# A change to a kernel

A Trainium2 kernel in raw Bass. Each change is traced through the code before it is run; then its result is given, and at the end why.

## The inputs

From the reference program:

~~~python
D_MODEL = 1024
BATCH = 1
SEQ = 256
DEPTH = 1
SSD_HEADS = 16
SSD_HEAD_DIM = 64
SSD_INNER = SSD_HEADS * SSD_HEAD_DIM
SSD_GROUPS = 2
SSD_STATE = 128
SSD_CONV = 4
SSD_CHUNK = 128
CONV_CH = SSD_INNER + 2 * SSD_GROUPS * SSD_STATE
SB_HEADS = 8
SB_HEAD_DIM = 64
SB_INNER = SB_HEADS * SB_HEAD_DIM
SB_BLOCK = 128
N_BRANCH = 2
MEM_LEN = 256
XA_HEADS = 4
XA_HEAD_DIM = 128
XA_INNER = XA_HEADS * XA_HEAD_DIM
N_EXPERTS = 32
TOP_K = 4
D_FF = D_MODEL
SWIGLU_LIMIT = 7.0
SWIGLU_ALPHA = 1.702
MOE_BLOCK = 256
EPS = 1e-6
SPLIT_Z = SSD_INNER
SPLIT_XBC = SPLIT_Z + CONV_CH
SPLIT_DT = SPLIT_XBC + SSD_HEADS
SPLIT_Q = SPLIT_DT + SB_INNER
SPLIT_K = SPLIT_Q + SB_INNER
SPLIT_V = SPLIT_K + SB_INNER
N_IN = SPLIT_V + N_BRANCH * D_MODEL
kernel_name = "hybrid_ssd_stickbreak_moe_block"
~~~

The reference program's inputs, by name, type and shape:

~~~text
x: float32 [1, 256, 1024]
mem: float32 [1, 256, 1024]
g_mix: float32 [1, 1024]
w_in: float32 [1, 1024, 6160]
conv_w: float32 [1, 4, 1536]
conv_b: float32 [1, 1536]
dt_bias: float32 [1, 16]
a_log: float32 [1, 16]
d_skip: float32 [1, 16]
g_ssd: float32 [1, 1024]
w_ssd_out: float32 [1, 1024, 1024]
w_sb_out: float32 [1, 512, 1024]
w_out: float32 [1, 1024, 1024]
g_xattn: float32 [1, 1024]
g_mem: float32 [1, 1024]
w_xq: float32 [1, 1024, 512]
w_xkv: float32 [1, 1024, 1024]
w_xo: float32 [1, 512, 1024]
g_moe: float32 [1, 1024]
w_router: float32 [1, 1024, 32]
b_router: float32 [1, 32]
w_gu: float32 [1, 32, 1024, 2048]
b_gu: float32 [1, 32, 2048]
w_down: float32 [1, 32, 1024, 1024]
b_down: float32 [1, 32, 1024]
g_final: float32 [1024]
~~~

## The kernel

This version passes the check below. Parts that the changes do not touch are left out, as marked.

~~~python
from contextlib import ExitStack
import numpy as np
import concourse.bass as bass
from concourse import mybir
F32 = mybir.dt.float32
F32R = mybir.dt.float32r
BF16 = mybir.dt.bfloat16
U32 = mybir.dt.uint32
I32 = mybir.dt.int32
ALU = mybir.AluOpType
ACT = mybir.ActivationFunctionType
AX = mybir.AxisListType
P = 128
D = 1024
T = 256
TB = T // P
KD = D // P
EPS = 1e-6
H_SSD, PD, NST, GRP = 16, 64, 128, 2
CONV = 4
NCB = (D + 2 * GRP * NST) // P
# ... lines 22 to 24 left out
NE, TOPK, FF = 32, 4, 1024
LIM, ALPHA = 7.0, 1.702
# ... lines 27 to 33 left out
CH = 2048
SW = 512
SLOTS = 64
GE = 4
BODY = 8
NIT = NE // BODY
NPASS = T // SLOTS
GROUPS = NPASS * NE // GE
TABW = (GROUPS + 1) * GE
PAIRS = 8
GU_PR = KD // 2
EXP_PR = GU_PR + FF // P // 4
# ... lines 46 to 61 left out
FIRST = {}
for _n, _s in enumerate(STRIPES):
    FIRST.setdefault(_s[0], _n)
CHUNKS = [(n, c) for n, st in enumerate(STRIPES) for c in range(st[3] // 4)]
# ... lines 66 to 68 left out
FRONT_CH = len(CHUNKS)
EMPTIED = sorted(range(len(STRIPES)), key=lambda n: CHUNK_AT[(n, STRIPES[n][3] // 4 - 1)])
def emptied(n):
    if STRIPES[n][0] == "xbc":
        return "conv", 4 * (n + 1)
    before = EMPTIED[:EMPTIED.index(n) + 1]
# ... lines 75 to 101 left out
    return (HALF_SLOT + 2 * (m % SPLIT)) // 2
KV_SMALL, GATES_XN = RING // 2, RING // 2 + 1
PAIR_ORDER = [1, X_SLOT // 2, KV_SMALL, halves_pair(FRONT_CH - 3), 0, GATES_XN,
              halves_pair(FRONT_CH - 2), halves_pair(FRONT_CH - 1)]
STEP_PR = BODY * EXP_PR
# ... lines 107 to 112 stand in the diff
    return 16 * ((m - 1 - PAIRS) // PAIRS + 2)
TR_X, TR_Y, TR_MEM, TR_MERGED, TR_H1, TR_H2 = range(6)
NORMED = [1, 3, 5, 7]
WARM = (18, 8)
XLO = {TR_MERGED: (2, 4)}
# ... lines 118 to 120 left out
ROW_CW = 4 * KD
ROW_CB = ROW_CW + CONV * NCB
ROWS = ROW_CB + NCB
def build(nc, x, mem, g_mix, w_in, conv_w, conv_b, dt_bias, a_log, d_skip, g_ssd, w_ssd_out,
# ... lines 125 to 129 left out
    with ctx:
        def sb(name, shape, dt=F32):
            return ctx.enter_context(nc.sbuf_tensor(name, shape, dt))
        def sem(name):
            return ctx.enter_context(nc.semaphore(name))
# ... lines 135 to 141 left out
        nT = sb("nT", [P, KD, T])
# ... lines 143 to 164 left out
        spare = sb("spare", [P, 2, CH])
        pcol = sb("pcol", [P, ROWS])
        ident = sb("ident", [P, P])
# ... lines 168 to 176 left out
        wr = sb("wr", [P, KD, NE])
# ... lines 178 to 182 left out
        lg = sb("lg", [P, TB, NE])
# ... lines 184 to 233 left out
        rankx, gatex = (junk_t[:, i * TB * TABW:(i + 1) * TB * TABW].rearrange("p (b e) -> p b e", b=TB)
# ... lines 235 to 238 left out
        xgT = [xs[:].rearrange("p b d -> p (b d)").rearrange("p (k s) -> p k s", k=KD),
               nT]
        gl = xbuf[:, 0:512]
        ul = xbuf[:, 512:1024]
        sg = xbuf[:, 1024:1536]
        actv = xbuf[:, 1536:2048]
        actT = xbuf[:, 2048:2560].rearrange("p (c s) -> p c s", c=4)
        yb = xbuf[:, 2560:3072]
        onehot = scr[:, 0, :].rearrange("p (b e s) -> p b e s", b=TB, e=GE)
        gatehot = scr[:, 1:3, :].rearrange("p b (e u s) -> p b e u s", e=GE, u=2)
        oh4 = scr[:, 2, 0:TB * TOPK * NE].rearrange("p (b j e) -> p b j e", b=TB, j=TOPK)
        ohg = xbuf[:, 2048:2048 + TB * TOPK * NE].rearrange("p (b j e) -> p b j e", b=TB, j=TOPK)
        hotT = scr[:, 3, 2 * P:4 * P].rearrange("p (b t) -> p b t", b=TB)
# ... lines 252 to 258 left out
        def pair_at(m, first):
            if first and m == PAIRS:
                return None, spare[:, :, :]
            n = m if first and m < PAIRS else (m - 1) % PAIRS
            q = PAIR_ORDER[n]
            return n, ({KV_SMALL: kv_small, GATES_XN: gates_xn}[q][:, :, :] if q >= RING // 2
                       else ring[:, 2 * q:2 * q + 2, :])
        ps = ctx.enter_context(nc.psum_tensor("ps", [P, 8, 512], F32))
# ... lines 267 to 269 left out
        pair_full = [sem(f"pair_full{i}") for i in range(PAIRS)]
        chunk_used = sem("chunk_used")
# ... lines 272 to 295 left out
        sb_lg, sb_exp, sb_log, sb_sp, sb_acc, sb_min, sb_w, sb_wm, sb_o, sb_out = map(
            sem, ("sb_lg", "sb_exp", "sb_log", "sb_sp", "sb_acc", "sb_min", "sb_w", "sb_wm", "sb_o", "sb_out"))
        xa_lg, xa_max, xa_exp, xa_prob, xa_tr, xa_trout, xa_o, xa_oout, xa_olo = map(
            sem, ("xa_lg", "xa_max", "xa_exp", "xa_prob", "xa_tr", "xa_trout", "xa_o", "xa_oout", "xa_olo"))
        xo_half, h2_added, h2_act, h2_dve, wr_ready = map(
            sem, ("xo_half", "h2_added", "h2_act", "h2_dve", "wr_ready"))
        rt_done, rt_max, rt_exp, rt_mask, rk_done, rk_ready, gt_out = map(
            sem, ("rt_done", "rt_max", "rt_exp", "rt_mask", "rk_done", "rk_ready", "gt_out"))
        hot_ready, gathered, gather_out = sem("hot_ready"), sem("gathered"), sem("gather_out")
        gl_ready, gu_read, sg_ready, act_ready = map(
            sem, ("gl_ready", "gu_read", "sg_ready", "act_ready"))
        ht_done, ht_out, at_done, at_out, yb_ready, comb_done, y_done, yb_last, up_ready, \
            gatehot_made, sel_ready = map(
            sem, ("ht_done", "ht_out", "at_done", "at_out", "yb_ready", "comb_done", "y_done",
                  "yb_last", "up_ready", "gatehot_made",
# ... lines 311 to 317 stand in the diff
            for k in tiles:
                eng.wait_ge(hi_ready, hi_count(m, k))
                c = slice(k * SW, (k + 1) * SW)
                ops.tensor_tensor(w_lo[:, m % SPLIT, c], ring_slot(m)[:, c], w_hi[:, m % SPLIT, c],
                                  ALU.subtract).then_inc(lo_ready[name], 1)
        def overflow_cond(eng):
            eng.wait_ge(rk_ready, 2)
            return eng.value_load(cnt_i[0:1, 0:1], min_val=0, max_val=T) > SLOTS
        @block.sync
        def _(sp_):
            sp_.dma_start(h[:], x[0].rearrange("(b p) d -> p b d", p=P)).then_inc(x_in, 16)
            for row, vec, n in ((ROW_MIX, g_mix, KD), (ROW_XATTN, g_xattn, KD), (ROW_MEM, g_mem, KD),
                                (ROW_SSD, g_ssd, KD), (ROW_CB, conv_b, NCB)):
                sp_.dma_start(prow[row:row + n, :], vec[0].rearrange("(k p) -> k p", p=P)).then_inc(prm_in, 16)
            sp_.dma_start(prow[ROW_CW:ROW_CB, :],
                          conv_w[0].rearrange("j (k p) -> (j k) p", p=P)).then_inc(prm_in, 16)
            for m, (n, c) in enumerate(CHUNKS):
# ... lines 335 to 338 left out
                src = mats[mat][c * 4 * P:(c + 1) * 4 * P, col:col + SW]
                sp_.dma_start(ring_slot(m).rearrange("p (k n) -> p k n", k=4),
                              src.rearrange("(k p) n -> p k n", p=P)).then_inc(slot_full[slot(m)], 16)
                if m == RING_SPLIT - 1:
                    sp_.dma_start(w_dt[:], w_in[0, :, COL_DT:COL_Q].rearrange("(k p) n -> p k n", p=P)
                                  ).then_inc(dtw_in, 16)
                    for i, vec in enumerate((dt_bias, a_log, d_skip)):
                        sp_.dma_start(head_rows[:, i, :], vec[0].partition_broadcast(P)).then_inc(dtw_in, 16)
                if m == RING_SPLIT + 1:
                    sp_.dma_start(wr[:].rearrange("p (c k) n -> p c k n", k=2),
                                  w_router[0].rearrange("(c p k) n -> p c k n", p=P, k=2)).then_inc(late_in, 16)
                    sp_.dma_start(gmoe[:].rearrange("p (c k) -> p c k", k=2),
                                  g_moe[0].rearrange("(c p k) -> p c k", p=P, k=2)).then_inc(late_in, 16)
                    sp_.dma_start(brt[:], b_router[0].partition_broadcast(P)).then_inc(late_in, 16)
                if m == CHUNK_AT[(FIRST["gate"] + 3, 1)]:
                    sp_.wait_ge(ydiag, 8)
# ... lines 355 to 363 stand in the diff
                    sp_.dma_start(bdn, b_down[0]).then_inc(moe_in, 16)
                if m == CHUNK_AT[(FIRST["xq"], 0)]:
                    sp_.wait_ge(chunk_used, products_done(FIRST["sb_out"] + 2))
                    sp_.dma_start(gfin, g_final.partition_broadcast(P)).then_inc(gf_in, 16)
            def first_free(q):
                if PAIR_ORDER[q] in (0, 1):
                    eng, count = lo_count(FRONT_CH - 1 if PAIR_ORDER[q] == 0 else LAST_RAW + 1)
                    sp_.wait_ge(lo_ready[eng], count)
                elif PAIR_ORDER[q] == X_SLOT // 2:
                    eng, count = lo_count(LAST_RAW + 2)
                    sp_.wait_ge(lo_ready[eng], count)
                    sp_.wait_ge(chunk_used, products_done(FIRST["xq"]))
                elif PAIR_ORDER[q] == KV_SMALL:
                    sp_.wait_ge(normed, NORMED[TR_MERGED])
                    sp_.wait_ge(xa_lg, H_XA)
                    sp_.wait_ge(chunk_used, products_done(FIRST["xv"]))
                elif PAIR_ORDER[q] == GATES_XN:
                    sp_.wait_ge(xa_o, 2)
# ... lines 382 to 421 stand in the diff
            sp_.wait_ge(out_sem, 16 * TB)
        @block.gpsimd
        def _(pool):
            def root(name, c0, cols, width, dve_sums=0):
                pool.wait_ge(sq_done, SQUARED[name])
# ... lines 427 to 429 left out
                nc.gpsimd.tensor_scalar(s, s, 1.0 / width, EPS, ALU.mult, ALU.add).then_inc(mean_sq, 1)
# ... lines 431 to 475 left out
        def _(pe):
            mm = nc.tensor.matmul
# ... lines 478 to 668 left out
            def sb_values(i):
                b0 = 4 + 2 * (i % 2)
                pe.wait_ge(sb_wm, i + 1)
                for e in range(2):
                    hd = 2 * i + e
                    o = ps[64 * e:64 * e + 64, b0, :]
                    mm(o[:, 0:T], v[:, 0, hd * DH:(hd + 1) * DH], wsb[i % 2][:, e, 0:T], start=True, stop=False,
                       skip_group_check=True)
# ... lines 677 to 747 left out
            n = FIRST["xo"]
            stripe(n, oT2)
            pe.wait_ge(stripe_out[emptied(n - 1)[0]], emptied(n - 1)[1])
            token_products(n + 1, oT2, 0, 2 * ((n + 1) % 2), None, blocks=(0,))
            def h_transposes(half, b, bank):
                for c in range(2):
                    for k in range(2):
# ... lines 755 to 765 stand in the diff
            h_transposes(0, 1, 5)
            token_products(n + 1, oT2, 0, 2 * ((n + 1) % 2), None, blocks=(1,))
            pe.wait_ge(wr_ready, 1)
            pe.wait_ge(h2_act, 1)
            router(0, 0)
            pe.wait_ge(h2_added, 1)
            h_transposes(1, 0, 7)
            pe.wait_ge(h2_dve, 1)
            router(0, 1)
            pe.wait_ge(h2_added, 2)
            h_transposes(1, 1, 4)
            pe.wait_ge(h2_act, 2)
            router(1, 0).then_inc(rt_done, 1)
            pe.wait_ge(h2_dve, 2)
            router(1, 1).then_inc(rt_done, 1)
            def bias(e):
                for q in range(2):
                    for half in range(2):
                        mm(ps[64 * half:64 * half + 64, 4 + q, :], sel[:, e, :],
                           bgu[:, q * FF + half * 512:q * FF + half * 512 + 512],
                           start=True, stop=False, skip_group_check=True)
            pe.wait_ge(moe_in, 32)
            pe.wait_ge(sel_ready, 1)
            bias(0)
            pe.wait_ge(rt_mask, 1)
            mm(ps[:, 7, 0:NE], u_strict[:], mask[:, 0, :], start=True, stop=True)
            pe.wait_ge(rt_mask, 2)
            mm(ps[:, 7, NE:2 * NE], ones[:], mask[:, 0, :], start=True, stop=False)
# ... lines 794 to 804 stand in the diff
                        i = mm(ps[:, bank, k * T:(k + 1) * T], hn2[:, b, (k0 + k) * P:(k0 + k + 1) * P],
                               onehot[:, b, :, :].rearrange("p e s -> p (e s)"), start=(b == 0), stop=(b == 1))
                i.then_inc(gathered, 1)
            def first_gather(k0):
                if k0 == 0:
                    pe.wait_ge(hot_ready, 1)
                    pe.wait_ge(normed_act, 3)
                elif k0 == 2:
                    pe.wait_ge(rk_ready, 1)
                else:
                    pe.wait_ge(gather_out, k0 // 2 - 1)
                gather(k0, 7 - k0 // 2 % 2)
# ... lines 817 to 822 left out
            def combine(done=comb_done, each=False):
                for b in range(TB):
                    if b and each:
                        i.then_inc(done, 1)
                    for half in range(2):
                        r = slice(64 * half, 64 * half + 64)
                        i = mm(ps[:, 2 * b + half, :], hotT[r, b, :], yb[r, :], start=False, stop=False,
                               skip_group_check=True)
                i.then_inc(done, 1)
            def down_bias(b, half):
                mm(ps[:, 2 * b + half, :], gateT[:, b, :], bdn[:, half * 512:half * 512 + 512],
                   start=False, stop=False, skip_group_check=True)
            def pair_wait(it, m, first):
                q, w = pair_at(m, first)
                if q is None:
                    pe.wait_ge(spare_full, pair_filled(m, first))
# ... lines 839 to 921 stand in the diff
                pe.wait_ge(gu_read, NE)
# ... lines 923 to 929 stand in the diff
        def _(act):
            af = nc.scalar.activation
            count = [0]
            def step(ins):
                count[0] += 1
                ins.then_inc(act_step, 1)
                act.wait_ge(act_step, count[0])
            sq = [0]
            def squares(src, c0):
# ... lines 939 to 941 left out
                af(junk[:, 0:src.shape[1]], src, ACT.Square, accum_out=ss[:, c0:c0 + 1]).then_inc(sq_done, 1)
# ... lines 943 to 953 left out
            def empty(n, func=ACT.Copy, scale=1.0, ahead=True):
# ... lines 955 to 960 left out
                src = ps[:, b0:b0 + 2, :]
                if layout == "channel":
                    src = src.rearrange("p b (c t) -> p (b c) t", t=T)
                    dst = {"q": qT, "k": kT, "xk": xkT, "xq": xqT}[name][:, 0:4, :]
                else:
                    dst = {"v": lambda: v[:, :, :], "xv": lambda: xv,
# ... lines 967 to 981 left out
            def high_tiles(tr, hi, gain, quarters, ready):
                for j in quarters:
                    act.wait_ge(tr_done, 4 * tr + j + 1)
                    for k in (2 * j, 2 * j + 1):
                        af(hi[:, k, :], ps[:, K_BANK[j], k % 2 * T:(k % 2 + 1) * T], ACT.Copy,
                           scale=gain[:, k:k + 1]).then_inc(ready, 1)
# ... lines 988 to 997 left out
            for n in range(3):
# ... lines 999 to 1001 left out
                for cb in range(4):
                    c = 4 * n + cb
                    src = ps[:, 2 * (n % 2) + cb // 2, (cb % 2) * T:(cb % 2 + 1) * T]
                    af(xcT[:, c, :], src, ACT.Identity, bias=pcol[:, ROW_CB + c:ROW_CB + c + 1],
                       scale=pcol[:, ROW_CW + 3 * NCB + c:ROW_CW + 3 * NCB + c + 1]).then_inc(tap_out, 1)
# ... lines 1007 to 1115 left out
            for hd in range(H_XA):
                act.wait_ge(xa_max, hd + 1)
                for b in range(TB):
                    u = 2 * hd + b
                    af(prob[:, u, :], ps[:, 4 + hd, b * T:(b + 1) * T], ACT.Exp, bias=xas[:, 0, u:u + 1],
                       scale=ss[:, 8 + b:9 + b], accum_out=xas[:, 1, u:u + 1]).then_inc(xa_exp, 1)
            empty(FIRST["xv"])
            for hd in range(H_XA):
                act.wait_ge(xa_tr, hd + 1)
                af(probT[:, hd].rearrange("p m t -> p (m t)"), ps[:, 4 + hd, :], ACT.Copy).then_inc(xa_trout, 1)
            for i in range(2):
                act.wait_ge(xa_o, i + 1)
                af(o_hi[:, 2 * i:2 * i + 2, :].rearrange("p h t -> p (h t)"), ps[:, 4 + i, :],
                   ACT.Copy).then_inc(xa_oout, 1)
            def h2_copy(half, bank):
                act.wait_ge(tr_done, 4 * TR_H2 + 2 * half + 1)
                af(nT[:, 4 * half:4 * half + 4, 0:P], ps[:, bank, :].rearrange("p (k t) -> p k t", k=4),
                   ACT.Copy).then_inc(h2_act, 1)
            h2_copy(0, 4)
            act.wait_ge(stripe_out["dve"], emptied(FIRST["xo"])[1])
            act.wait_ge(h2_added, 1)
            squares(h[:, 0, :], 10)
            act.wait_ge(h2_added, 2)
            squares(h[:, 1, :], 11)
            h2_copy(1, 7)
# ... lines 1141 to 1167 stand in the diff
        @block.vector
        def _(dve):
            V = nc.vector
            count = [0]
            def step(ins):
                count[0] += 1
                ins.then_inc(dve_step, 1)
                dve.wait_ge(dve_step, count[0])
# ... lines 1176 to 1208 left out
            def convolve(c):
                n, cb = c // 4, c % 4
                raw = ps[:, 2 * (n % 2) + cb // 2, (cb % 2) * T:(cb % 2 + 1) * T]
                for tap in range(3):
                    if tap == 0:
                        dve.wait_ge(tap_out, 2 * (c // 2) + 2)
                    back = CONV - 1 - tap
# ... lines 1216 to 1427 left out
            def h2_copy(half, bank):
                dve.wait_ge(tr_done, 4 * TR_H2 + 2 * half + 2)
                V.tensor_copy(nT[:, 4 * half:4 * half + 4, P:2 * P],
                              ps[:, bank, :].rearrange("p (k t) -> p k t", k=4)).then_inc(h2_dve, 1)
            def next_sel(col):
                V.tensor_copy(sel, identx[:, bass.ds(col, GE)].unsqueeze(2)
                              .broadcast_to([NE, GE, SLOTS])).then_inc(sel_ready, 1)
            dve.wait_ge(xo_half, 1)
            add_block(0)
            h2_copy(0, 5)
            dve.wait_ge(chunk_used, products_done(n))
            add_block(1)
            dve.wait_ge(consts, N_CONST)
            next_sel(0)
# ... lines 1442 to 1451 stand in the diff
                step(V.tensor_copy(idxf[:, b], idx8[:, b, 0:TOPK]))
                step(V.tensor_tensor(oh4[:, b], iota_e[:].unsqueeze(1).broadcast_to([P, TOPK, NE]),
                                     idxf[:, b].unsqueeze(2).broadcast_to([P, TOPK, NE]), ALU.is_equal))
                V.tensor_reduce(mask[:, b], oh4[:, b].rearrange("p j e -> p e j"), AX.X, ALU.add).then_inc(rt_mask, 1)
            V.tensor_scalar(rsm[:, 0:TB], top8[:, :, 0], -1.0, None, ALU.mult).then_inc(rt_max, 1)
            dve.wait_ge(rt_mask, 2)
# ... lines 1458 to 1462 left out
            def next_onehot(col, ins_sem):
                for b in range(TB):
                    i = V.tensor_tensor(onehot[:, b], iota_b,
                                        rankx[:, b, bass.ds(col, GE)].unsqueeze(2).broadcast_to([P, GE, SLOTS]),
                                        ALU.is_equal)
                    if b == TB - 1:
                        i.then_inc(ins_sem, 1)
            def take_gathered(buf, k0, bank=7):
                g = gmoe[:, k0:k0 + 2].unsqueeze(2).broadcast_to([P, 2, T])
                V.tensor_tensor(buf[:, k0:k0 + 2, :], ps[:, bank, :].rearrange("p (k s) -> p k s", k=2), g,
                                ALU.mult).then_inc(gather_out, 1)
# ... lines 1474 to 1482 left out
            V.tensor_reduce(gate_d[:], ohg.rearrange("p b j e -> p b e j"), AX.X, ALU.add).then_inc(rt_mask, 1)
            dve.wait_ge(rt_mask, 3)
            step(V.memset(rankx[:, :, NPASS * NE:], -1.0))
            step(V.memset(gatex[:, :, NPASS * NE:], 0.0))
            for p_ in range(NPASS):
                c = slice(p_ * NE, (p_ + 1) * NE)
                if p_:
                    step(V.tensor_scalar(rankx[:, :, c], r0, -float(SLOTS * p_), None, ALU.add))
                step(V.tensor_copy(gatex[:, :, c], gate_d[:]))
            V.memset(yb, 0.0).then_inc(yb_ready, 1)
# ... lines 1493 to 1539 stand in the diff
                dve.wait_ge(gathered, NE + GE)
# ... lines 1541 to 1550 stand in the diff
                dve.wait_ge(rstd, 6 + b)
                V.scalar_tensor_tensor(out=xn[:, b, :], in0=whole[b], scalar=ss[:, 12 + b:13 + b], in1=gfin,
                                       op0=ALU.mult, op1=ALU.mult).then_inc(out_ready, 1)
_INS = ["x", "mem", "g_mix", "w_in", "conv_w", "conv_b", "dt_bias", "a_log", "d_skip", "g_ssd", "w_ssd_out",
        "w_sb_out", "w_out", "g_xattn", "g_mem", "w_xq", "w_xkv", "w_xo", "g_moe", "w_router", "b_router",
        "w_gu", "b_gu", "w_down", "b_down", "g_final"]
# ... lines 1557 to 1569 left out
~~~

## The check

Each version is built for the chip and then run in the instruction-level simulator with its race detector on. The run must end, and the outputs must be finite and agree with the reference within bounds. A version can fail by a data race, a semaphore race, a deadlock, NaN or inf, wrong values, a read of memory that it has not written, or a refusal by the build. The simulator fills memory that was never written with NaN and refuses most reads of bytes that still belong to an earlier tile.

## Change 1, to the kernel above

~~~diff
--- before.py
+++ after.py
@@ -107,6 +107,11 @@
 assert (LAST_RAW % RING_SPLIT, RING_SPLIT, X_SLOT) == (2, 5, 5)
 assert STEP_PR % PAIRS == 0
 assert sorted(PAIR_ORDER) == list(range(PAIRS))
+DN_PR = EXP_PR - GU_PR
+def gu_at(j, c, first):
+    return c if first and j == 0 else j * EXP_PR - DN_PR + c
+def dn_at(j, c):
+    return j * EXP_PR - DN_PR + GU_PR + c
 def pair_filled(m, first):
     if first and m <= PAIRS:
         return 16
@@ -311,7 +316,7 @@
                   "sel_ready"))
         dve_step, act_step = sem("dve_step"), sem("act_step")
         out_sem, out_ready = sem("out_sem"), sem("out_ready")
-        tail_full, spare_full = sem("tail_full"), sem("spare_full")
+        tail_full, spare_full, seeded = sem("tail_full"), sem("spare_full"), sem("seeded")
         block = ctx.enter_context(nc.Block())
         def low_part(eng, ops, name, m, tiles=range(KT)):
             eng.wait_ge(slot_full[slot(m)], filled(m))
@@ -355,9 +360,8 @@
                     sp_.wait_ge(xw_ready, 1)
                     sp_.dma_start(memx[:], mem[0].rearrange("(b p) d -> p b d", p=P)).then_inc(mem_in, 16)
                 if m == CHUNK_AT[(FIRST["xk"], 0)]:
-                    r = (PAIRS - EXP_PR) * 2 * P
-                    sp_.dma_start(spare[:, :, :], w_gu[0, PAIRS // EXP_PR, r:r + 2 * P, :].rearrange(
-                        "(p k) n -> p k n", p=P)).then_inc(spare_full, 16)
+                    sp_.dma_start(spare[:, :, :].rearrange("p a (k n) -> p (a k) n", k=2), w_down[0, 0, 0:4 * P, :]
+                                  .rearrange("(p k) n -> p k n", p=P)).then_inc(spare_full, 16)
                 if m == CHUNK_AT[(FIRST["xk"], 1)]:
                     sp_.wait_ge(sb_o, 4)
                     sp_.dma_start(bgu, b_gu[0]).then_inc(moe_in, 16)
@@ -382,40 +386,53 @@
                 else:
                     sp_.wait_ge(chunk_used, next(m for m in range(FRONT_CH - SPLIT, FRONT_CH)
                                                  if PAIR_ORDER[q] == halves_pair(m)) + 1)
-            def expert_pairs(it, g, first=False, last=False):
+            def gate_up_rows(e, c):
+                return w_gu[0, bass.ds(e, 1), c * 2 * P:(c + 1) * 2 * P, :].rearrange("e (p k) n -> p (e k) n", p=P)
+            def down_rows(e, c):
+                return w_down[0, bass.ds(e, 1), c * 4 * P:(c + 1) * 4 * P, :].rearrange(
+                    "e (p k) n -> p (e k) n", p=P)
+            def pair_free(it, m, first):
+                if first and m < PAIRS:
+                    first_free(m)
+                else:
+                    back = PAIRS + (first and m <= 2 * PAIRS)
+                    sp_.wait_ge(chunk_used, it * STEP_PR + (FRONT_CH + m - back + 1))
+            def fetch_gate_up(it, m, e, c, first=False):
+                q, w = pair_at(m, first)
+                pair_free(it, m, first)
+                sp_.dma_start(w, gate_up_rows(e, c)).then_inc(pair_full[q], 16)
+            def fetch_down(it, m, e, c, first=False, tail=False):
+                q, w = pair_at(m, first)
+                pair_free(it, m, first)
+                src, dst = down_rows(e, c), w.rearrange("p a (k n) -> p (a k) n", k=2)
+                if tail:
+                    sp_.dma_start(dst[:, 0:2, :], src[:, 0:2, :]).then_inc(pair_full[q], 16)
+                    sp_.dma_start(dst[:, 2:4, :], src[:, 2:4, :]).then_inc(tail_full, 16)
+                else:
+                    sp_.dma_start(dst, src).then_inc(pair_full[q], 16)
+            def expert_pairs(it, first=False):
                 for j in range(BODY):
-                    for c in range(EXP_PR):
-                        m = j * EXP_PR + c
-                        q, w = pair_at(m, first)
-                        if q is None:
+                    for c in range(GU_PR):
+                        fetch_gate_up(it, gu_at(j, c, first), it * BODY + j, c, first)
+                    for c in range(DN_PR):
+                        if (first and j == 0) or (first and dn_at(j, c) == PAIRS):
                             continue
-                        to_fill = pair_full[q]
-                        if first and m < PAIRS:
-                            first_free(m)
-                        else:
-                            back = PAIRS + (first and m <= 2 * PAIRS)
-                            sp_.wait_ge(chunk_used, it * STEP_PR + (FRONT_CH + m - back + 1))
-                        if c < GU_PR:
-                            src = w_gu[0, bass.ds(g * BODY + j, 1), c * 2 * P:(c + 1) * 2 * P, :]
-                            sp_.dma_start(w, src.rearrange("e (p k) n -> p (e k) n", p=P)).then_inc(to_fill, 16)
-                        else:
-                            r = (c - GU_PR) * 4 * P
-                            src = w_down[0, bass.ds(g * BODY + j, 1), r:r + 4 * P, :].rearrange(
-                                "e (p k) n -> p (e k) n", p=P)
-                            dst = w.rearrange("p a (k n) -> p (a k) n", k=2)
-                            if last and m == STEP_PR - 1:
-                                sp_.dma_start(dst[:, 0:2, :], src[:, 0:2, :]).then_inc(to_fill, 16)
-                                sp_.dma_start(dst[:, 2:4, :], src[:, 2:4, :]).then_inc(tail_full, 16)
-                            else:
-                                sp_.dma_start(dst, src).then_inc(to_fill, 16)
-            expert_pairs(0, 0, first=True)
-            with sp_.Fori(1, NIT - 1) as g:
-                expert_pairs(g, g)
-            expert_pairs(NIT - 1, NIT - 1, last=True)
+                        fetch_down(it, dn_at(j, c), it * BODY + (j - 1), c, first)
+            def overflow_pairs(it, g):
+                for j in range(BODY):
+                    for c in range(GU_PR):
+                        fetch_gate_up(it, j * EXP_PR + c, g * BODY + j, c)
+                    for c in range(DN_PR):
+                        fetch_down(it, j * EXP_PR + GU_PR + c, g * BODY + j, c)
+            expert_pairs(0, first=True)
+            with sp_.Fori(1, NIT) as g:
+                expert_pairs(g)
+            for c in range(DN_PR):
+                fetch_down(NIT, dn_at(0, c), NE - 1, c, tail=c == DN_PR - 1)
             with sp_.If(overflow_cond(sp_)):
                 with sp_.Fori(1, NPASS) as p_:
                     with sp_.Fori(0, NIT) as g:
-                        expert_pairs(p_ * NIT + g, g)
+                        overflow_pairs(p_ * NIT + g, g)
             for b in range(TB):
                 sp_.wait_ge(out_ready, b + 1)
                 sp_.dma_start(out[0, b * P:(b + 1) * P, :], xn[:, b, :]).then_inc(out_sem, 16)
@@ -755,11 +772,10 @@
                         i = nc.tensor.transpose(ps[:, bank, (2 * c + k) * P:(2 * c + k + 1) * P],
                                                 pair_rows(h)[:, b, 2 * half + c, k, :], ident[:])
                 i.then_inc(tr_done, 1)
-            LOGITS = (6, 2 * (n % 2))
             def router(half, b):
                 for k in range(4 * half, 4 * half + 4):
-                    i = mm(ps[:, LOGITS[b], 0:NE], nT[:, k, b * P:(b + 1) * P], wr[:, k, :],
-                           start=(k == 0), stop=(k == KD - 1))
+                    i = mm(ps[:, 6, b * NE:(b + 1) * NE], nT[:, k, b * P:(b + 1) * P], wr[:, k, :],
+                           start=(k == 0 and b == 0), stop=(k == KD - 1), skip_group_check=True)
                 return i
             pe.wait_ge(stripe_out["dve"], emptied(n)[1])
             h_transposes(0, 0, 4)
@@ -794,11 +810,6 @@
             mm(ps[:, 7, NE:2 * NE], u_strict[:], mask[:, 1, :], start=False, stop=True).then_inc(rk_done, 1)
             mm(ps[:, 6, 0:NE], ones[:], mask[:, 0, :], start=True, stop=False)
             mm(ps[:, 6, 0:NE], ones[:], mask[:, 1, :], start=False, stop=True).then_inc(rk_done, 1)
-            for b in range(TB):
-                for half in range(2):
-                    i = mm(ps[:, 2 * b + half, :], ident[:], h[:, b, half * 512:half * 512 + 512],
-                           start=True, stop=False, skip_group_check=True)
-            i.then_inc(comb_done, 1)
             def gather(k0, bank=7):
                 for k in range(2):
                     for b in range(TB):
@@ -839,83 +850,116 @@
                 else:
                     pe.wait_ge(pair_full[q], it * (16 * STEP_PR // PAIRS) + pair_filled(m, first))
                 return w
+            def gate_up(it, j, m0, first=False, with_gathers=False):
+                xg = xgT[j // GE]
+                for k in range(KD):
+                    if with_gathers and k % 2 == 0:
+                        pe.wait_ge(gather_out, k // 2 + 1)
+                    if k % 2 == 0:
+                        gu = pair_wait(it, m0 + k // 2, first)
+                    w = gu[:, k % 2, :]
+                    for q in range(2):
+                        for half in range(2):
+                            i = mm(ps[64 * half:64 * half + 64, 4 + q, :],
+                                   xg[:, k, (j % GE) * SLOTS:(j % GE + 1) * SLOTS],
+                                   w[:, q * FF + half * 512:q * FF + half * 512 + 512],
+                                   start=False, stop=(k == KD - 1), skip_group_check=True)
+                    if k % 2:
+                        i.then_inc(chunk_used, 1)
+                    if with_gathers and k in (1, 3):
+                        first_gather(k + 3)
+            def down(it, m0, first=False, tail=False):
+                for k in range(FF // P):
+                    if k % 4 == 0:
+                        w = pair_wait(it, m0 + k // 4, first).rearrange("p a (k n) -> p (a k) n", k=2)
+                    if tail and k == FF // P - 2:
+                        pe.wait_ge(tail_full, 16)
+                    fh, c = k // 4, k % 4
+                    for half in range(2):
+                        i = mm(ps[64 * half:64 * half + 64, 6, :], actT[:, c, fh * 64:fh * 64 + 64],
+                               w[:, k % 4, half * 512:(half + 1) * 512],
+                               start=(k == 0), stop=(k == FF // P - 1), skip_group_check=True)
+                    if k % 4 == 3:
+                        i.then_inc(chunk_used, 1)
+            def turn_hot(j):
+                for b in range(TB):
+                    i = nc.tensor.transpose(ps[:, 6, b * P:(b + 1) * P],
+                                            gatehot[:, b, j % GE].rearrange("p u s -> p (u s)"), ident[:])
+                i.then_inc(ht_done, 1)
+            def turn_act():
+                for c in range(4):
+                    i = nc.tensor.transpose(ps[:, 7, c * P:(c + 1) * P], actv[:, c * P:(c + 1) * P], ident[:])
+                i.then_inc(at_done, 1)
             def experts(it, first=False, last=False):
                 for j in range(BODY):
                     n = it * BODY + j
-                    end = last and j == BODY - 1
-                    xg = xgT[j // GE]
-                    if first and j == 0:
+                    begin, end = first and j == 0, last and j == BODY - 1
+                    if begin:
                         first_gather(0)
                         first_gather(2)
                     elif j % GE == 0:
                         pe.wait_ge(gather_out, it * 8 + (4 * (j // GE) + 4))
-                    for k in range(KD):
-                        m = j * EXP_PR + k // 2
-                        if first and j == 0 and k % 2 == 0:
-                            pe.wait_ge(gather_out, k // 2 + 1)
-                        if k % 2 == 0:
-                            gu = pair_wait(it, m, first)
-                        w = gu[:, k % 2, :]
-                        for q in range(2):
-                            for half in range(2):
-                                i = mm(ps[64 * half:64 * half + 64, 4 + q, :],
-                                       xg[:, k, (j % GE) * SLOTS:(j % GE + 1) * SLOTS],
-                                       w[:, q * FF + half * 512:q * FF + half * 512 + 512],
-                                       start=False, stop=(k == KD - 1), skip_group_check=True)
-                        if k % 2:
-                            i.then_inc(chunk_used, 1)
-                        if first and j == 0 and k in (1, 3):
-                            first_gather(k + 3)
-                    if first and j == 0:
+                    gate_up(it, j, gu_at(j, 0, first), first, with_gathers=begin)
+                    if begin:
                         turn_gates()
+                    else:
+                        pe.wait_ge(at_out, n)
                     if j % GE == 0:
                         pe.wait_ge(hot_ready, it * 2 + (j // GE + 2))
                     if not end:
                         gather(2 * (j % GE))
+                    if not begin:
+                        pe.wait_ge(ht_out, n)
+                        down(it, dn_at(j, 0), first)
                     if last and j < 4:
                         if j == 0:
                             pe.wait_ge(gt_out, 1)
                         down_bias(j // 2, j % 2)
-                    if first and j == 0:
-                        pe.wait_ge(gt_out, 1)
-                    else:
-                        pe.wait_ge(yb_ready, n + 1)
-                        combine()
-                    for b in range(TB):
-                        i = nc.tensor.transpose(ps[:, 6, b * P:(b + 1) * P],
-                                                gatehot[:, b, j % GE].rearrange("p u s -> p (u s)"),
-                                                ident[:])
-                    i.then_inc(ht_done, 1)
-                    if not end:
-                        pe.wait_ge(gather_out, it * 8 + (j + 5))
-                    pe.wait_ge(act_ready, n + 1)
-                    for c in range(4):
-                        i = nc.tensor.transpose(ps[:, 7, c * P:(c + 1) * P], actv[:, c * P:(c + 1) * P], ident[:])
-                    i.then_inc(at_done, 1)
                     if not end:
                         if j % GE == GE - 1:
                             pe.wait_ge(sel_ready, it * 2 + (j // GE + 2))
                         pe.wait_ge(gu_read, n + 1)
                         bias((j + 1) % GE)
+                    if begin:
+                        pe.wait_ge(gt_out, 1)
+                        pe.wait_ge(seeded, TB)
+                    else:
+                        pe.wait_ge(yb_ready, n + 1)
+                        combine()
+                    if not end:
+                        pe.wait_ge(gather_out, it * 8 + (j + 5))
+                    pe.wait_ge(act_ready, n + 1)
+                    turn_act()
+                    turn_hot(j)
+            def overflow_experts(it):
+                for j in range(BODY):
+                    n = it * BODY + j
+                    if j % GE == 0:
+                        pe.wait_ge(gather_out, it * 8 + (4 * (j // GE) + 4))
+                    gate_up(it, j, j * EXP_PR)
+                    if j % GE == 0:
+                        pe.wait_ge(hot_ready, it * 2 + (j // GE + 2))
+                    gather(2 * (j % GE))
+                    pe.wait_ge(yb_ready, n + 1)
+                    combine()
+                    turn_hot(j)
+                    pe.wait_ge(gather_out, it * 8 + (j + 5))
+                    pe.wait_ge(act_ready, n + 1)
+                    turn_act()
+                    if j % GE == GE - 1:
+                        pe.wait_ge(sel_ready, it * 2 + (j // GE + 2))
+                    pe.wait_ge(gu_read, n + 1)
+                    bias((j + 1) % GE)
                     pe.wait_ge(ht_out, n + 1)
                     pe.wait_ge(at_out, n + 1)
-                    for k in range(FF // P):
-                        m = j * EXP_PR + GU_PR + k // 4
-                        if k % 4 == 0:
-                            w = pair_wait(it, m, first).rearrange("p a (k n) -> p (a k) n", k=2)
-                        if end and k == FF // P - 2:
-                            pe.wait_ge(tail_full, 16)
-                        fh, c = k // 4, k % 4
-                        for half in range(2):
-                            i = mm(ps[64 * half:64 * half + 64, 6, :], actT[:, c, fh * 64:fh * 64 + 64],
-                                   w[:, k % 4, half * 512:(half + 1) * 512],
-                                   start=(k == 0), stop=(k == FF // P - 1), skip_group_check=True)
-                        if k % 4 == 3:
-                            i.then_inc(chunk_used, 1)
+                    down(it, j * EXP_PR + GU_PR)
             experts(0, first=True)
             with pe.Fori(1, NIT - 1) as g:
                 experts(g)
             experts(NIT - 1, last=True)
+            pe.wait_ge(ht_out, NE)
+            pe.wait_ge(at_out, NE)
+            down(NIT, dn_at(0, 0), tail=True)
             with pe.If(overflow_cond(pe)):
                 gather(2 * (GE - 1))
                 pe.wait_ge(sel_ready, NIT * 2 + 1)
@@ -923,7 +967,7 @@
                 bias(0)
                 with pe.Fori(1, NPASS) as p_:
                     with pe.Fori(0, NIT) as g:
-                        experts(p_ * NIT + g)
+                        overflow_experts(p_ * NIT + g)
             pe.wait_ge(yb_last, 1)
             combine(y_done, each=True)
         @block.scalar
@@ -1141,27 +1185,36 @@
             act.wait_ge(rstd, 5)
             for b in range(TB):
                 af(paired(hn2)[:, b], pair_rows(h)[:, b], ACT.Copy, scale=ss[:, 10 + b:11 + b]).then_inc(normed_act, 1)
+            for b in range(TB):
+                af(ps[:, 2 * b:2 * b + 2, :].rearrange("p a d -> p (a d)"), h[:, b], ACT.Copy).then_inc(seeded, 1)
             act.wait_ge(rt_max, 1)
             for b in range(TB):
                 af(g4[:, b, :], top8[:, b, 0:TOPK], ACT.Exp, bias=rsm[:, b:b + 1],
                    accum_out=rsm[:, 2 + b:3 + b]).then_inc(rt_exp, 1)
             act.wait_ge(rk_done, 3)
             af(gateT[:].rearrange("p b t -> p (b t)"), ps[0:NE, 6, 0:T], ACT.Copy).then_inc(gt_out, 1)
-            def experts(it):
+            def gate(n):
+                act.wait_ge(gl_ready, n + 1)
+                af(sg, gl, ACT.Sigmoid, scale=ALPHA).then_inc(sg_ready, 1)
+            def take_hot(n):
+                act.wait_ge(ht_done, n + 1)
+                af(hotT.rearrange("p b t -> p (b t)"), ps[:, 6, 0:2 * P], ACT.Copy).then_inc(ht_out, 1)
+            def take_act(n):
+                act.wait_ge(at_done, n + 1)
+                af(actT.rearrange("p c s -> p (c s)"), ps[:, 7, :], ACT.Copy).then_inc(at_out, 1)
+            with act.Fori(0, NIT) as g:
                 for j in range(BODY):
-                    n = it * BODY + j
-                    act.wait_ge(gl_ready, n + 1)
-                    af(sg, gl, ACT.Sigmoid, scale=ALPHA).then_inc(sg_ready, 1)
-                    act.wait_ge(ht_done, n + 1)
-                    af(hotT.rearrange("p b t -> p (b t)"), ps[:, 6, 0:2 * P], ACT.Copy).then_inc(ht_out, 1)
-                    act.wait_ge(at_done, n + 1)
-                    af(actT.rearrange("p c s -> p (c s)"), ps[:, 7, :], ACT.Copy).then_inc(at_out, 1)
-            with act.Fori(0, NIT) as g:
-                experts(g)
+                    gate(g * BODY + j)
+                    take_act(g * BODY + j)
+                    take_hot(g * BODY + j)
             with act.If(overflow_cond(act)):
                 with act.Fori(1, NPASS) as p_:
                     with act.Fori(0, NIT) as g:
-                        experts(p_ * NIT + g)
+                        for j in range(BODY):
+                            n = (p_ * NIT + g) * BODY + j
+                            gate(n)
+                            take_hot(n)
+                            take_act(n)
             for b in range(TB):
                 act.wait_ge(y_done, b + 1)
                 squares(ps[:, 2 * b:2 * b + 2, :].rearrange("p a d -> p (a d)"), 12 + b)
@@ -1442,10 +1495,9 @@
             h2_copy(1, 4)
             dve.wait_ge(rstd, 5)
             dve.wait_ge(late_in, 48)
-            logits_at = (6, 2 * (FIRST["xo"] % 2))
             for b in range(TB):
                 dve.wait_ge(rt_done, b + 1)
-                step(V.scalar_tensor_tensor(out=lg[:, b, :], in0=ps[:, logits_at[b], 0:NE],
+                step(V.scalar_tensor_tensor(out=lg[:, b, :], in0=ps[:, 6, b * NE:(b + 1) * NE],
                                             scalar=ss[:, 10 + b:11 + b], in1=brt[:], op0=ALU.mult, op1=ALU.add))
                 step(V.max(out=top8[:, b, :], in_=lg[:, b, :]))
                 step(V.max_index(out=idx8[:, b, :], in_max=top8[:, b, :], in_values=lg[:, b, :]))
@@ -1493,47 +1545,66 @@
             for k0 in range(0, KD, 2):
                 dve.wait_ge(gathered, k0 // 2 + 1)
                 take_gathered(xgT[0], k0, 7 - k0 // 2 % 2)
-            def take_down(it, j):
-                dve.wait_ge(chunk_used, it * STEP_PR + (FRONT_CH + j * EXP_PR))
-                dve.wait_ge(comb_done, it * BODY + j)
+            def selections(it, j):
+                gr = it * 2 + j // GE
+                dve.wait_ge(hot_ready, it * 2 + (j // GE + 1))
+                for b in range(TB):
+                    i = V.tensor_tensor(gatehot[:, b],
+                                        onehot[:, b].unsqueeze(2).broadcast_to([P, GE, 2, SLOTS]),
+                                        gatex[:, b, bass.ds(gr * GE, GE)].unsqueeze(2).unsqueeze(2)
+                                        .broadcast_to([P, GE, 2, SLOTS]), ALU.mult)
+                i.then_inc(gatehot_made, 1)
+                dve.wait_ge(gathered, it * 8 + (j + 4))
+                dve.wait_ge(gatehot_made, it * 2 + (j // GE + 1))
+                next_onehot(gr * GE + GE, hot_ready)
+            def activations(n, used):
+                dve.wait_ge(chunk_used, used)
+                V.tensor_scalar(gl, ps[:, 4, :], LIM, None, ALU.min).then_inc(gl_ready, 1)
+                V.tensor_scalar(ul, ps[:, 5, :], LIM, -LIM, ALU.min, ALU.max).then_inc(gu_read, 1)
+                dve.wait_ge(gl_ready, n + 1)
+                dve.wait_ge(gu_read, n + 1)
+                V.scalar_tensor_tensor(out=ul, in0=ul, scalar=1.0, in1=gl, op0=ALU.add,
+                                       op1=ALU.mult).then_inc(up_ready, 1)
+                dve.wait_ge(up_ready, n + 1)
+                dve.wait_ge(sg_ready, n + 1)
+                V.tensor_tensor(actv.rearrange("s (k q) -> s k q", k=4), ul.rearrange("s (q k) -> s k q", k=4),
+                                sg.rearrange("s (q k) -> s k q", k=4), ALU.mult).then_inc(act_ready, 1)
+            def take_down(used, combined):
+                dve.wait_ge(chunk_used, used)
+                if combined is not None:
+                    dve.wait_ge(comb_done, combined)
                 return V.tensor_copy(yb, ps[:, 6, :])
-            def experts(it, last=False, before=False):
+            def experts(it, first=False, last=False):
                 for j in range(BODY):
                     n = it * BODY + j
-                    end = last and j == BODY - 1
-                    if before:
-                        take_down(it, j).then_inc(yb_ready, 1)
+                    begin, end = first and j == 0, last and j == BODY - 1
+                    base = it * STEP_PR
                     if j % GE == 0:
-                        gr = it * 2 + j // GE
-                        dve.wait_ge(hot_ready, it * 2 + (j // GE + 1))
-                        for b in range(TB):
-                            i = V.tensor_tensor(gatehot[:, b],
-                                            onehot[:, b].unsqueeze(2).broadcast_to([P, GE, 2, SLOTS]),
-                                            gatex[:, b, bass.ds(gr * GE, GE)].unsqueeze(2).unsqueeze(2)
-                                            .broadcast_to([P, GE, 2, SLOTS]), ALU.mult)
-                        i.then_inc(gatehot_made, 1)
-                        dve.wait_ge(gathered, it * 8 + (j + 4))
-                        dve.wait_ge(gatehot_made, it * 2 + (j // GE + 1))
-                        next_onehot(gr * GE + GE, hot_ready)
-                    dve.wait_ge(chunk_used, it * STEP_PR + (FRONT_CH + j * EXP_PR + GU_PR))
-                    V.tensor_scalar(gl, ps[:, 4, :], LIM, None, ALU.min).then_inc(gl_ready, 1)
-                    V.tensor_scalar(ul, ps[:, 5, :], LIM, -LIM, ALU.min, ALU.max).then_inc(gu_read, 1)
-                    dve.wait_ge(gl_ready, n + 1)
-                    dve.wait_ge(gu_read, n + 1)
-                    V.scalar_tensor_tensor(out=ul, in0=ul, scalar=1.0, in1=gl, op0=ALU.add,
-                                           op1=ALU.mult).then_inc(up_ready, 1)
-                    dve.wait_ge(up_ready, n + 1)
-                    dve.wait_ge(sg_ready, n + 1)
-                    V.tensor_tensor(actv.rearrange("s (k q) -> s k q", k=4), ul.rearrange("s (q k) -> s k q", k=4),
-                                    sg.rearrange("s (q k) -> s k q", k=4), ALU.mult).then_inc(act_ready, 1)
+                        if not begin:
+                            dve.wait_ge(ht_done, n)
+                        selections(it, j)
+                    activations(n, base + (FRONT_CH + gu_at(j, GU_PR, first)))
                     if not end:
                         dve.wait_ge(gathered, it * 8 + (j + 5))
                         take_gathered(xgT[1 - j // GE], 2 * (j % GE))
                     if j % GE == GE - 1:
                         next_sel((it * 2 + (j // GE + 1)) * GE)
-                    if not before and not end:
-                        take_down(it, j + 1).then_inc(yb_ready, 1)
-            with dve.Fori(0, NIT - 1) as g:
+                    if not begin:
+                        take_down(base + (FRONT_CH + dn_at(j, DN_PR)),
+                                  None if first and j == 1 else n - 1).then_inc(yb_ready, 1)
+            def overflow_experts(it):
+                for j in range(BODY):
+                    n = it * BODY + j
+                    take_down(it * STEP_PR + (FRONT_CH + j * EXP_PR), n - 1).then_inc(yb_ready, 1)
+                    if j % GE == 0:
+                        selections(it, j)
+                    activations(n, it * STEP_PR + (FRONT_CH + j * EXP_PR + GU_PR))
+                    dve.wait_ge(gathered, it * 8 + (j + 5))
+                    take_gathered(xgT[1 - j // GE], 2 * (j % GE))
+                    if j % GE == GE - 1:
+                        next_sel((it * 2 + (j // GE + 1)) * GE)
+            experts(0, first=True)
+            with dve.Fori(1, NIT - 1) as g:
                 experts(g)
             experts(NIT - 1, last=True)
             with dve.If(overflow_cond(dve)):
@@ -1541,10 +1612,10 @@
                 take_gathered(xgT[0], 2 * (GE - 1))
                 with dve.Fori(1, NPASS) as p_:
                     with dve.Fori(0, NIT) as g:
-                        experts(p_ * NIT + g, before=True)
+                        overflow_experts(p_ * NIT + g)
                 dve.wait_ge(chunk_used, FRONT_CH + NPASS * NE * EXP_PR)
-                dve.wait_ge(comb_done, NPASS * NE)
-            take_down(NIT, 0).then_inc(yb_last, 1)
+                dve.wait_ge(comb_done, NPASS * NE - 1)
+            take_down(FRONT_CH + NE * EXP_PR, NE - 1).then_inc(yb_last, 1)
             whole = [ps[:, 2 * b:2 * b + 2, :].rearrange("p a d -> p (a d)") for b in range(TB)]
             dve.wait_ge(gf_in, 16)
             for b in range(TB):
~~~

### Trace

1. Hunks in order.
- Helpers: `DN_PR` = 6 − 4 = 2; `gu_at`, `dn_at` renumber the weight pairs.
- New semaphore `seeded`.
- `spare` now loads `w_down[0, 0, 0:4 * P, :]`.
- Sync: gate/up of expert j, then down of expert j−1; two tail fetches; `overflow_pairs` keeps the old order.
- PE `router`: both token blocks into bank 6, columns `b * NE`, `start` only at k == 0, b == 0.
- PE: the identity matmuls that seeded banks 0–3 with `h`, and their `comb_done` increment, are removed.
- PE `experts` reordered; `overflow_experts`; a final `down(NIT, ...)`.
- ACT: copies `h` into banks 0–3 (`seeded`); `take_act` now precedes `take_hot`.
- DVE: logits read from bank 6; `experts` reordered; `comb_done` counts drop by one.

2. Constants: `GU_PR` = 4, `EXP_PR` = 6, `STEP_PR` = 48, `NIT` = 4. First trip: j=0 gate/up pairs 0–3; j=1 gate/up 4–7, down 8, 9; j=2 gate/up 10–13, down 14, 15; j=7 gate/up 40–43, down 44, 45. Later trips: j=0 gate/up −2..1, down 2, 3. Does a negative m break the slot sequence? Pair 45 uses slot 44 % 8 = 4; m = −2 uses (−3) % 8 = 5. For `it` = 1, m = −2 the printed last line of `pair_filled` gives 16·((−11)//8 + 2) = 0, so the wait is 96 + 0. Slot 5 was filled at global pairs 5, 14, 22, 30, 38, 46: six fills, 96. The count agrees. Pair 8 is `spare`, down rows 0–511 of expert 0, which is `dn_at(1, 0)`. Tail pairs are 192 − 2 + 4 = 194? `dn_at(0, 0)` = −2 + 4 = 2, so with `it` = 4 the global index is 194.

3. That number disagrees with the total of 32·6 = 192 pairs, so it is resolved here. Trip 3, j=7: `dn_at(7, 1)` = 42 − 2 + 4 + 1 = 45, global 144 + 45 = 189. The two remaining pairs are global 190 and 191, which is `it` = 4 with m = −2, −1, that is `gu_at(0, c)`. The tail code instead uses `fetch_down(NIT, dn_at(0, c), ...)`, m = 2 and 3, global 194 and 195.

4. Sync tail, m = 2. Slot (2 − 1) % 8 = 1. `pair_free(4, 2, False)` waits `chunk_used >= 192 + FRONT_CH + 2 − 8 + 1` = FRONT_CH + 187. For m = 3: slot 2, FRONT_CH + 188. PE reaches FRONT_CH + 190 after trip 3, so both waits are met. Are those slots free? Slot 1 last held global 186 ((186 − 1) % 8 = 1), consumed at count 187; slot 2 held global 187, consumed at 188. The waits cover exactly those readers, so no overwrite race arises.

5. PE tail: `down(NIT, dn_at(0, 0), tail=True)` calls `pair_wait(4, 2, False)`: `pair_full[1] >= 4 * 96 + pair_filled(2, False)`. `pair_filled(2)` = 16·((−7)//8 + 2) = 16·(−1 + 2) = 16, total 400, 25 fills. Fills of slot 1: global 1 (first trip, n = m), then 10, 18, …, 186, which is (186 − 10)/8 + 1 = 23 fills, then the tail: 25 fills, 400. For m = 3: 16·((−6)//8 + 2) = 16, 400; slot 2 has global 2, then 11..187 (23), then the first tail half: 25. Both waits are met, `tail_full` covers the second half, and `chunk_used` ends at FRONT_CH + 192, which `take_down(FRONT_CH + NE * EXP_PR, NE - 1)` needs. The offset is harmless on the path without overflow.

6. Overflow path. `overflow_pairs(4, 0)` starts at m = 0, slot 7, PE wait 384 + 16·((−9)//8 + 2) = 384. Slot 7 has global 7, 16, …, 184: 1 + 22 = 23 fills; the new fill makes 24, 384. Slot 0 (m = 1): 0, 9..185 = 24 fills already, while the wait is 384 + 16 = 400, met by the new fill. Slot 1 (m = 2) waits 400, which the tail already reached: a wait met early. This runs only if an expert holds more than 64 tokens; the mean is 256·4/32 = 32, so it is possible, not certain.

7. Router accumulation. `router(0, 0)` k=0 clears bank 6's bits and writes columns 0–31; `router(0, 1)` finds columns 32–63 clear and overwrites, then adds. The Trainium skill, "PSUM — Partial Sum Buffer", allows this idiom for disjoint columns. The sums are right.

8. Router reads. DVE for b = 0 waits `rt_done >= 1`, incremented by the last matmul of `router(1, 0)`, then reads `ps[:, 6, 0:NE]`. PE continues: `pe.wait_ge(h2_dve, 2)`, then `router(1, 1)` writes `ps[:, 6, NE:2 * NE]` on all 128 partitions. Does anything order the two? `h2_dve` reaches 2 at `h2_copy(1, 4)`, which DVE issues before the logit loop, so PE does not wait on the read. DVE's read waits on `rstd`, `late_in` and `rt_done >= 1`; `rstd` comes from `squares` on `h` through GpSimd, none of it after `router(1, 1)`. Before the change block 1 went to bank `2 * (n % 2)`, apart from bank 6. The same PSUM page states that a TensorE write and a VectorE read on one bank and quadrant collide even on disjoint columns, and that guarding goes by bank. The pair is unordered on every schedule, outside any condition.

9. ACT seed. The copies into banks 0–3 are fp32 writes, legal for ScalarE. They follow `squares(h[:, 1, :], 11)` behind `h2_added >= 2` and `rstd >= 5`; `add_block` is left out, so its banks are not traced. PE waits `seeded >= TB` before any `combine`. `combine` has `start=False`, so it adds only where the written-bits are set by the earlier `token_products`, whose lines are left out. A wrong sum here would come later than step 8.

10. Expert loop on bank 6. `turn_hot(j)` follows `combine`, which waits `yb_ready >= n + 1`, raised by `take_down`'s read of bank 6; at j=0 `gt_out` covers it. `down` of the next trip waits `ht_out >= n`. Bank 7: `gather` follows `at_out >= n`, and `turn_act` follows `gather_out`. `hotT` is rewritten after `ht_done`, which follows `combine`. `comb_done`: the first combine is n = 1, so `take_down` at n waits n − 1; the last wait of 31 matches 31 combines. `yb_ready` is 1 from the memset and n + 1 after `take_down` at n. `gatehot` is rewritten after `ht_done >= n`. No cycle appears: PE's waits at trip n need DVE work that depends only on PE work issued earlier.

11. Weighing. The bank 6 conflict of step 8 comes before the expert loop and does not depend on data or timing; the early wait of step 6 needs overflow, and the seed question of step 9 would show only in the outputs. The forecast is a data race: DVE's logit read of bank 6 against the writes of `router(1, 1)`.

Verdict before the run: it fails with a data race (chance of passing: 22 in 100).

### Result

The version failed with a data race.

~~~text
PsumBankConflict: PSUM bank conflict (core 0): DVE READ(ps) and the earlier PE WRITE(ps) both use PSUM bank 6, partitions 0-31, and nothing orders them: the earlier instruction is PE instruction #1665 and engine DVE is only synchronized with PE instructions through #1661.
Prior Instruction I-3513 :  PE Matmult out=[dt.float32@ps_set+3104:[[4096, 128], [1, 32]]] in=[dt.float32@wr_set+224:[[256, 128], [1, 32]], dt.float32@nT_set+1920:[[2048, 128], [1, 128]]] start_tensor_calc=False stop_tensor_calc=True tile_size=(128, 128) tile_position=(0, 0)  update:S[rt_done]++1
Current Instruction I-7154 : DVE TensorScalarPtr wait:S[rt_done]>=1 out=[dt.float32@lg_set:[[64, 128], [1, 32]]] in=[dt.float32@ps_set+3072:[[4096, 128], [1, 32]], dt.float32@ss_set+10:[[16, 128], [1, 1]], dt.float32@brt_set:[[32, 128], [1, 32]]] op0=AluOpType.mult reverse0=False op1=AluOpType.add reverse1=False apply_transpose=False is_tensor_scalar_addr=False is_scalar_tensor_tensor=True is_tensor_tensor_scan=False negate_second_output=False  update:S[dve_step]++1
~~~

## Trying a fix

Step 8 found it: PE #1665, writing offset 3104, is the last matmul of `router(1, 1)`. DVE's read at 3072 waits only for `rt_done` 1, hence PE #1661. Both blocks now share bank 6, so the first read must wait for both increments.

~~~diff
--- before.py
+++ after.py
@@ -1497,5 +1497,5 @@
             dve.wait_ge(late_in, 48)
             for b in range(TB):
-                dve.wait_ge(rt_done, b + 1)
+                dve.wait_ge(rt_done, TB)
                 step(V.scalar_tensor_tensor(out=lg[:, b, :], in0=ps[:, 6, b * NE:(b + 1) * NE],
                                             scalar=ss[:, 10 + b:11 + b], in1=brt[:], op0=ALU.mult, op1=ALU.add))
~~~

With `rt_done` at 2, `router(1, 1)` has ended before either logit read. PE gets there on `h2_dve` and `h2_added`, which DVE raises before the loop, so no cycle forms; the next bank 6 write waits for `rt_mask` 2, after both reads. The remaining risks are the ACT seed's written-bits and the reordered expert loop. If overflow runs, the tail's pairs 194 and 195 still give an early wait, which this patch leaves. Chance of passing: 77 in 100.

The patched version passed the check.

The run confirms that waiting for both `rt_done` increments removes the fault; the patched version was not run on a chip. The patch is a cure: while both blocks share bank 6, the first read needs an order against `router(1, 1)`. The try's "must wait for both increments" is too strict, for a wait of PE on that read before `router(1, 1)` would order the pair too. It gives up block 0's logit read overlapping `router(1, 1)`; a bank of its own for block 1, outside the seeded banks 0–3 and if one can be kept free, would keep that overlap. The overflow tail that the forecast mentions stays unmended, and the pass does not prove it.

## Why change 1 failed

The Trainium skill, "PSUM — Partial Sum Buffer", states that a TensorE write and a VectorE read in one bank and quadrant collide even on disjoint columns, raising an error and corrupting reads. A chip is harmed whenever the two accesses overlap in time. In the original kernel `LOGITS` gave block 1 a different bank, so waiting for one `rt_done` increment was enough for block 0's read.

The trace in hindsight. Step 8 decided it and holds.

Step 6's early wait (400 on slot 1) stands in the patched version, whose tail fetches are unchanged. Step 6 stopped short: in the overflow path m = 6 waits 400 on slot 5, which has 23 + 1 = 24 fills, 384. Its next fill needs `chunk_used` at FRONT_CH + 199 while PE stands at FRONT_CH + 198, a hang. Step 6 also missed that the overflow fetches for m = 2 and m = 3 wait only for FRONT_CH + 187 and FRONT_CH + 188, so they can overwrite the tail's pairs in slots 1 and 2 before PE reads them. The check passed all the same, so the branch was likely not taken.

Step 9 rested on left-out lines (`add_block`, `token_products`). The patched version keeps the ACT seed, and its pass settles the written-bits doubt for the simulator only.

To carry over. When a change packs two matmul outputs into one PSUM bank, check that each ScalarE or VectorE access to that bank is ordered against every TensorE write to the same 32-partition quadrants of it, not only the write to its own columns. Correct `start` flags do not provide that order.
